# A change to a kernel

A Trainium2 kernel in raw Bass. Each change is traced through the code before it is run; then its result is given, and at the end why.

## The inputs

From the reference program:

~~~python
D_MODEL = 1024
BATCH = 1
SEQ = 256
DEPTH = 2
GRID_W = 64
CTX_LEN = 256
N_MIXERS = 3
D_FF = 4 * D_MODEL
DEEPNORM_ALPHA = (2 * DEPTH) ** 0.25
DEEPNORM_BETA = (8 * DEPTH) ** -0.25
LN_EPS = 1e-5
RMS_EPS = 1e-6
GLA_HEADS = 4
GLA_DK = D_MODEL // 2
GLA_DV = D_MODEL
GLA_HK = GLA_DK // GLA_HEADS
GLA_HV = GLA_DV // GLA_HEADS
GLA_RANK = 16
GLA_GATE_NORM = 16.0
GLA_CHUNK = 64
GLA_IN = 2 * GLA_DK + 2 * GLA_DV + 2 * GLA_RANK
SSD_DI = 2 * D_MODEL
SSD_HEADDIM = 64
SSD_HEADS = SSD_DI // SSD_HEADDIM
SSD_GROUPS = 8
SSD_REP = SSD_HEADS // SSD_GROUPS
SSD_STATE = 128
SSD_CONV = 5
SSD_CHUNK = 64
SSD_GN = SSD_GROUPS * SSD_STATE
SSD_CONV_DIM = SSD_DI + 2 * SSD_GN
SSD_IN = SSD_DI + SSD_CONV_DIM + 2 * SSD_HEADS
HY_ORDER = 2
HY_SHORT = 3
HY_EMB = 33
HY_FW = 64
HY_DECAY_TARGET = 1e-2
HY_FAST_DECAY = 0.3
HY_SLOW_DECAY = 1.5
HY_FILTER_GAIN = 0.05
HEAD_DIM = 64
ROPE_BASE = 10000.0
EPS = 1e-6
NEG_INF = -1e30
Q_BLOCK = 128
NA_HEADS = 8
NA_WIN_R = 8
NA_WIN_C = 16
def setup_inputs(seed=0):
    out = dict(first_inputs(seed))
    for name, value in second_inputs(seed + 1).items():
        if name != "x":
            out[name + "_2"] = value
    return out
def setup_inputs(seed=0):
    import zlib
    import numpy as np
    out = dict(_drawn_inputs(seed))
    spreads = {}
    factors = {'gla_b_a2': 5.122,
     'gla_norm': 8.0,
     'ssd_conv_b': 8.0,
     'ssd_d': 8.0,
     'ssd_norm': 8.0,
     'na_rpb_2': 8.0,
     'na_q_g_2': 8.0,
     'na_k_g_2': 8.0,
     'mla_cq_g_2': 8.0,
     'mla_ckv_g_2': 6.794,
     'mla_q_g_2': 8.0,
     'mla_k_g_2': 8.0,
     'diff_q_g_2': 8.0,
     'diff_k_g_2': 8.0,
     'diff_lk1_2': 5.045,
     'diff_lq2_2': 8.0,
     'diff_lk2_2': 3.063,
     'diff_subln_g_2': 3.768}
    for name, (base, spread) in spreads.items():
        noise = np.random.default_rng([zlib.crc32(name.encode()), seed]).standard_normal(out[name].shape)
        drawn = base * np.exp(spread * noise) if base else spread * noise
        out[name] = __import__('jax').numpy.asarray(drawn.astype(out[name].dtype))
    for name, factor in factors.items():
        out[name] = (out[name] * factor).astype(out[name].dtype)
    return out
~~~

## The kernel

This version passes the check below. Parts that the changes do not touch are left out, as marked.

~~~python
import math
from contextlib import ExitStack, contextmanager, nullcontext
import concourse.bass as bass
from concourse import mybir
from concourse.alu_op_type import AluOpType as ALU
F32 = mybir.dt.float32
F32R = mybir.dt.float32r
U8 = mybir.dt.uint8
ACT = mybir.ActivationFunctionType
AX_X = mybir.AxisListType.X
P = 128
D = 1024
KD = D // P
NCTX = 256
NLAT = 256
T = NCTX + NLAT
TT = T // P
CTX, LAT, ALL = (0, NCTX), (NCTX, T), (0, T)
ROW = 64
NCH = T // ROW
DEPTH = 2
# ... lines 22 to 24 left out
DFF = 4 * D
# ... lines 26 to 28 left out
SG, SREP, SHD, SN = 8, 4, 64, 128
SH = SG * SREP
SDI = SH * SHD
# ... lines 32 to 36 left out
MQK, MNOPE, MROPE = 96, 64, 32
# ... lines 38 to 46 left out
AHEAD = 3
# ... lines 48 to 52 left out
AM = 2 * SLOT // P
# ... lines 54 to 63 left out
    half = NCH // 2
# ... lines 65 to 89 left out
    def sem(self, name):
        name = SHARED.get(name, name)
        if name not in self.sems:
            self.sems[name] = self.ctx.enter_context(self.nc.semaphore(name))
            self.total[name] = self.base[name] = 0
        return self.sems[name]
    def tick(self, name, by=1):
        sem = self.sem(name)
        self.total[SHARED.get(name, name)] += by * self.times
        return sem
    def nth(self, name, n):
        self.sem(name)
        return self.base[SHARED.get(name, name)] + n
    def all(self, name):
        self.sem(name)
        return self.total[SHARED.get(name, name)]
# ... lines 106 to 115 left out
        for n, (src, kt, w) in enumerate(sources):
# ... lines 117 to 160 left out
    def stream(self, sp, phase, ahead=False):
# ... lines 162 to 179 left out
    def round_weights(self, act, upto):
        upto = min(upto, len(self.slots) - 1)
        for n in range(self.next_split["act"], upto + 1):
            if self.slots[n][3]:
                if self.round_nth[n] > RING:
                    name, count = self.split_release[self.round_nth[n] - 1 - RING]
                    act.wait_ge(self.sem(name), count)
                act.wait_ge(*self.weights_in(n))
                act.activation(self.high(self.whi_r, n), self.slot(n), ACT.Copy)\
                    .then_inc(self.tick("weights_rounded"), 1)
        self.next_split["act"] = max(self.next_split["act"], upto + 1)
    def split_weights(self, engine, name, upto):
        upto = min(upto, len(self.slots) - 1)
# ... lines 193 to 198 left out
    def last_slot(self, g):
        return self.tiles[g][0]
# ... lines 201 to 217 left out
        _, engine, nth = self.tiles[g]
# ... lines 219 to 332 left out
        b.psum = ctx.enter_context(nc.psum_tensor("psum", [P, 8, 512], F32))
# ... lines 334 to 339 left out
        b.H1 = b.sb(ctx, "h1", [P, KD, T])
# ... lines 341 to 372 left out
C_NORMG, C_SSDN, C_BADA2, C_GLAN, C_GLAB, C_CQG, C_CKVG, C_SUBLN = \
    (1, 0), (1, 16), (1, 32), (1, 80), (1, 82), (1, 90), (1, 96), (1, 100)
C_NAQ, C_NAK, C_DFQ, C_DFK, C_MLQ, C_MLK, C_LAM = (1, 102), (1, 104), (1, 106), (1, 108), (1, 110), (1, 112), (1, 114)
C_ADAB, C_DTB, C_ALOG = (2, 0), (2, 96), (2, 97)
C_CONVW = (3, 0)
def column(b, where, n, rows=P):
    t = where[0] + (where[1] + n) // P
    j = (where[1] + n) % P
    return b.cols[0:rows, t, j:j + 1]
# ... lines 382 to 412 left out
        half = DFF // 2
# ... lines 414 to 490 left out
    bias = b.cols[:, where[0], where[1] + m0:where[1] + m0 + AM].rearrange("p (q t) -> p q t", q=4)
# ... lines 492 to 504 left out
        elif not blk and vec in (2, 5):
# ... lines 506 to 568 left out
        src = self.b.psum[:, self.TURNED, :].rearrange("p (t v h w) -> p h t v w", t=4, v=2, h=2)
# ... lines 570 to 589 left out
        bias = b.cols[:, where[0], at:at + KD].rearrange("p (h t) -> p h t", h=2).unsqueeze(3).broadcast_to([P, 2, KD // 2, 2])
# ... lines 591 to 599 left out
        elif not blk and vec in (2, 5):
# ... lines 601 to 615 left out
        self.b, self.tok, self.rows, self.crow, self.room = b, tok, rows, crow, room
# ... lines 617 to 704 left out
        src = b.psum[:, self.TURNED[z], 0:2 * P].rearrange("p (t a c w) -> p a c t w", t=2, a=2, c=2)
        bias = b.cols[:, C_ADAB[0], C_ADAB[1]:C_ADAB[1] + 2 * KD]
# ... lines 707 to 778 left out
    def vector(self, dve):
        b = self.b
        for n in range(2 * KD):
            dve.wait_ge(b.sem("tile_turned"), b.nth("tile_turned", n + 1))
            dve.tensor_copy(self.tokens[n], b.psum[:, 5 + n % 3, 0:2 * P]).then_inc(b.tick("tile_copied"), 1)
        dve.wait_ge(b.sem("columns_turned"), b.nth("columns_turned", 1))
        dve.tensor_copy(b.cols[:, 4, :], b.psum[:, 3, 0:P])
        dve.tensor_copy(b.cols[:, 0:4, :], b.psum[:, 2, :].rearrange("p (a b) -> p a b", a=4))\
            .then_inc(b.tick("columns_copied"), 1)
        dve.wait_ge(b.sem("columns_copied"), b.nth("columns_copied", 1))
        scale = b.cols[:, C_ADAB[0], C_ADAB[1] + KD:C_ADAB[1] + 2 * KD]
        dve.tensor_scalar(scale, scale, 1.0, None, ALU.add).then_inc(b.tick("vectors_shifted"), 1)
        dve.wait_ge(b.sem("vectors_shifted"), b.nth("vectors_shifted", 1))
        self.finish(dve, 0)
# ... lines 793 to 821 left out
    src = b.bank(g)
    if rate is not None:
        src, (a, e) = rate[1], seg
# ... lines 825 to 855 left out
        half = self.n // 2
# ... lines 857 to 875 left out
    def scalar(self, act, m):
        b = self.b
        if m == 0:
            act.wait_ge(b.sem("mean_spread"), b.nth("mean_spread", 1))
            act.activation(self.shift[:], b.psum[:, self.SHIFT, 0:self.n], ACT.Copy, scale=1.0 / P)\
                .then_inc(b.tick("mean_copied"), 1)
        self.wait_tile(act, m)
        if m >= self.RING:
            act.wait_ge(b.sem("squares_summed"), b.nth("squares_summed", max(m - self.RING, 1)))
        act.activation(self.sq[:, m % self.RING, :], self.tile(m), ACT.Square).then_inc(b.tick("tile_squared"), 1)
# ... lines 886 to 980 left out
    def scalar(self, act, m):
        b = self.b
        super().scalar(act, m)
        if m >= self.RING:
            act.wait_ge(b.sem("weighed_added"), b.nth("weighed_added", max(m - self.RING, 1)))
        act.activation(self.weighed[:, m % self.RING, :], self.tile(m), ACT.Square, scale=column(b, C_LNG, self.w0 + m))\
            .then_inc(b.tick("tile_weighed"), 1)
# ... lines 988 to 1025 left out
    act.activation(x, x, ACT.Identity, bias=column(b, C_LNB, w), scale=column(b, C_LNG, w)).then_inc(b.tick("layer_normed"), 1)
# ... lines 1027 to 1259 left out
        tok = b.H2[:, :, NCTX:T].rearrange("p k (t f) -> p t k f", t=2)
# ... lines 1261 to 1490 left out
def gla_project(b, qT, kT, v, gate, cum, room):
    d = b.dram
    st = ExitStack()
    with st:
# ... lines 1495 to 1498 left out
        lx = b.sb(st, "gla_lx", [P, 2, T])
        le = b.sb(st, "gla_le", [P, 2, T])
# ... lines 1501 to 1505 left out
        with b.stage() as block:
            a0, _, at, _ = b.phases["gla_a"]
            q0, _, qt, _ = b.phases["gla_qk"]
# ... lines 1509 to 1533 left out
            def _(pe):
                front.tensor(pe)
                b.first_products_by_token(pe, "gla_v0", lambda k, j: front.beside(pe, k, j))
                def logits(n):
# ... lines 1538 to 1541 left out
                    if n >= 3:
                        pe.wait_ge(b.sem("logit_read"), b.nth("logit_read", n - 2))
                    pe.matmul(b.psum[:, 4 + n % 3, :], wa[:, z, h * GDK:(h + 1) * GDK], aT[:],
                                    start=True, stop=True).then_inc(b.tick("logit_ready"), 1)
# ... lines 1546 to 1573 left out
            def _(act):
# ... lines 1575 to 1582 left out
                def log_gate(n):
                    if n >= 2:
                        act.wait_ge(b.sem("gate_summed"), b.nth("gate_summed", n - 1))
                    act.wait_ge(b.sem("logit_ready"), b.nth("logit_ready", n + 1))
                    act.activation(lx[:, n % 2, :], b.psum[:, 4 + n % 3, :], ACT.Identity,
                                         bias=column(b, C_GLAB, n)).then_inc(b.tick("logit_read"), 1)
                    act.wait_ge(b.sem("logit_read"), b.nth("logit_read", n + 1))
                    for f, kw in ((ACT.Abs, {}), (ACT.Exp, {"scale": -1.0}), (ACT.Ln, {"bias": 1.0})):
                        src = lx if f == ACT.Abs else le
                        ins = act.activation(le[:, n % 2, :], src[:, n % 2, :], f, **kw)
                        if f == ACT.Ln:
                            ins.then_inc(b.tick("softplus_ready"), 1)
# ... lines 1595 to 1600 stand in the diff
                    act.activation(v[:, j, 0:512], b.bank(vt + j), ACT.Copy).then_inc(b.reads_out(vt + j), 1)
                b.round_weights(act, a0 + AHEAD)
                act.wait_ge(b.sem("product_done"), at + 1)
                act.activation(aT[:], b.bank(at)[0:2 * QUAD, :], ACT.Copy).then_inc(b.reads_out(at), 1)
                for s in range(2):
                    for j in range(4):
                        g = qt + 4 * s + j
                        b.round_weights(act, b.last_slot(g) + AHEAD)
                        act.wait_ge(b.sem("product_done"), g + 1)
                        dst = (qT, kT)[s][:, j, :]
                        act.activation(dst, b.bank(g), ACT.Copy, scale=GDK ** -0.5 if s == 0 else 1.0)\
# ... lines 1612 to 1618 stand in the diff
                    b.round_weights(act, b.last_slot(gt + m) + AHEAD)
                    act.wait_ge(b.sem("product_done"), gt + m + 1)
# ... lines 1621 to 1629 left out
            def _(dve):
# ... lines 1631 to 1653 left out
                def sum_gates(n):
                    z, h = n // GH, n % GH
                    dve.wait_ge(b.sem("softplus_ready"), b.nth("softplus_ready", n + 1))
                    dve.scalar_tensor_tensor(le[:, n % 2, :], lx[:, n % 2, :], 0.0, le[:, n % 2, :],
                                                       ALU.min, ALU.subtract).then_inc(b.tick("dve_step"), 1)
                    dve.wait_ge(b.sem("dve_step"), b.all("dve_step"))
# ... lines 1660 to 1665 left out
                    ins.then_inc(b.tick("gate_summed"), 1)
# ... lines 1667 to 1683 left out
def gla_core(b, qk, v, cum, oT, stat):
    d = b.dram
    qT, kT = qk[:, :, 0, :], qk[:, :, 1, :]
    INV = 1.0 / GATE_NORM
# ... lines 1688 to 1750 left out
                sp.wait_ge(b.sem("gate_summed"), b.nth("gate_summed", 0))
# ... lines 1752 to 1817 left out
                pe.wait_ge(b.sem("logit_read"), b.nth("logit_read", 0))
# ... lines 1819 to 2151 left out
def ssd_layer(b):
    st = ExitStack()
    with st:
        xs = b.sb(st, "ssd_x", [P, TT, SDI])
# ... lines 2156 to 2161 left out
        tok = b.sb(st, "ssd_tok", [P, 6, 2 * SH])
# ... lines 2163 to 2174 left out
def ssd_project(b, xs, bt, bT, cT, z, s, tok, dskip, rows, pick, unit, hide):
# ... lines 2176 to 2185 left out
    with st:
# ... lines 2187 to 2193 left out
        with b.stage() as block:
            x0, _, xt, xn = b.phases["ssd_xbc"]
# ... lines 2196 to 2227 left out
                pool.wait_ge(b.sem("cum_ready"), b.nth("cum_ready", 2))
# ... lines 2229 to 2234 left out
            def _(act):
                def step(*a, **k):
                    act.activation(*a, **k).then_inc(b.tick("act_step"), 1)
                    act.wait_ge(b.sem("act_step"), b.all("act_step"))
# ... lines 2239 to 2263 left out
                act.wait_ge(b.sem("cum_ready"), b.nth("cum_ready", 1))
# ... lines 2265 to 2274 left out
                for m in range(xn):
# ... lines 2276 to 2286 left out
                    if m == NB + 2:
                        act.wait_ge(b.sem("decays_turned"), b.nth("decays_turned", 1))
                        act.activation(tok[:].rearrange("p a r -> p (a r)"), b.psum[:, 4, 0:6 * R], ACT.Copy)\
                            .then_inc(b.tick("cum_ready"), 1)
            @block.vector
            def _(dve):
                def step(ins):
                    ins.then_inc(b.tick("dve_step"), 1)
                    dve.wait_ge(b.sem("dve_step"), b.all("dve_step"))
# ... lines 2296 to 2299 left out
                dve.wait_ge(b.sem("softplus_ready"), b.nth("softplus_ready", 1))
# ... lines 2301 to 2309 left out
                dve.wait_ge(b.sem("dve_step"), b.all("dve_step"))
# ... lines 2311 to 2318 left out
                dve.tensor_scalar(wt[r, 0:NCTX], cum[r, 0:NCTX], cum[r, 0:1], None, ALU.subtract)\
                    .then_inc(b.tick("cum_ready"), 1)
                def conv_tile(m):
                    dve.wait_ge(b.sem("product_done"), xt + m + 1)
                    if NC <= m < NB + NC:
                        dve.wait_ge(b.sem("tokens_turned"), b.nth("tokens_turned", m - NC + 1))
                    elif m >= NB + NC:
                        dve.wait_ge(b.sem("c_activated"), b.nth("c_activated", m - NC - NB + 1))
                    segs = 2 if m < NB else 1
                    c0 = T - segs * NLAT
                    src = b.bank(xt + m)[:, c0:T].rearrange("p (s t) -> p s t", s=segs)
                    dst = conv[:, m % NC, c0:T].rearrange("p (s t) -> p s t", s=segs)
                    def tap(k):
                        return column(b, C_CONVW, 32 * k + m)
                    mid = SCONV // 2
                    step(dve.tensor_scalar(dst, src, tap(mid), column(b, C_CONVB, m), ALU.mult, ALU.add))
                    for k in (0, 1, 3, 4):
                        off = k - mid
                        o, i = (slice(-off, NLAT), slice(0, NLAT + off)) if off < 0 else (slice(0, NLAT - off), slice(off, NLAT))
                        ins = dve.scalar_tensor_tensor(dst[:, :, o], src[:, :, i], tap(k), dst[:, :, o], ALU.mult, ALU.add)
                        if k < 4:
                            step(ins)
                        else:
                            ins.then_inc(b.reads_out(xt + m), 1)
                for m in range(4):
                    conv_tile(m)
                dve.wait_ge(b.sem("decay_factors"), b.nth("decay_factors", 1))
                dve.tensor_tensor(wt[:, 0:NCTX], wt[:, 0:NCTX], dt[:, 0:NCTX], ALU.mult)
# ... lines 2347 to 2354 stand in the diff
    NE = 3
# ... lines 2356 to 2358 left out
    psum = b.psum[:].rearrange("p b n -> p (b n)")
    def heads(ap):
        return ap.rearrange("p (h w) -> p h w", w=SHD)
# ... lines 2362 to 2364 left out
    with st:
        mixers = b.sb(st, "ssd_work", [P, NE * EW])
        square = b.H2[:, 0:4, 0:NCTX].rearrange("p (i n) t -> p i n t", i=2)
        work = mixers[:, 0:4 * SDI].rearrange("p (a n) -> p a n", a=4)
# ... lines 2369 to 2379 left out
        with b.stage() as block:
# ... lines 2381 to 2384 left out
            def _(pe):
                def weighted(z, t, g):
# ... lines 2387 to 2399 stand in the diff
                        for t in range(2):
                            ins = pe.matmul(late(z)[:, g // 2, HW * (g % 2):HW * (g % 2) + HW], bt[:, t, g * SN:(g + 1) * SN],
# ... lines 2402 to 2404 left out
                def part_of(n):
                    z, t, half = n // 4, n // 2 % 2, n % 2
                    pe.wait_ge(b.sem("state_copied"), b.nth("state_copied", 3 + half if n < 2 else 4))
# ... lines 2408 to 2424 left out
                def segment(g, r, z):
                    u = g * UNITS + 2 * r + z
                    h = z * SH + g * SREP + r
                    if u >= SEGS:
                        pe.wait_ge(b.sem("decayed"), b.nth("decayed", u - SEGS + 1))
                    else:
                        pe.wait_ge(b.sem("state_copied"), b.nth("state_copied", 3 + u // 2))
                    o = b.psum[:, u % SEGS, 0:3 * P]
                    pe.matmul(o, pick_r[:, h:h + 1].broadcast_to([P, P]), rows_r, start=True, stop=False,
                              skip_group_check=True)
                    pe.matmul(o.rearrange("p (a t) -> p a t", t=P)[:, 0:3:2, :], unit_r,
                              hide_r[:, z, :].unsqueeze(1).broadcast_to([P, 2, P]), start=False, stop=True,
                              skip_group_check=True).then_inc(b.tick("row_spread"), 1)
# ... lines 2438 to 2466 left out
                states(0, 0)
# ... lines 2468 to 2477 stand in the diff
                    for z in range(2):
                        segment(2, r, z)
# ... lines 2480 to 2503 left out
            def _(act):
# ... lines 2505 to 2509 left out
                def copy_state(i):
                    act.wait_ge(b.sem("state_made"), b.nth("state_made", i + 1))
                    z, a = 1 - i // 2, i % 2 * SDI // 2
                    act.activation(s[:, z, a:a + SDI // 2], psum[:, z * SDI + a:z * SDI + a + SDI // 2], ACT.Copy)\
                        .then_inc(b.tick("state_copied"), 1)
                def squares(g):
                    act.wait_ge(b.sem("mixed_gated"), b.nth("mixed_gated", g + 1))
                    if g >= 3:
# ... lines 2518 to 2524 stand in the diff
                        act.wait_ge(b.sem("mixed"), b.nth("mixed", g - NE + 1))
# ... lines 2526 to 2533 stand in the diff
                            act.wait_ge(b.sem("row_spread"), b.nth("row_spread", u + 1))
                            act.activation(main(g)[:, r, z, :], b.psum[:, u % SEGS, 0:NLAT], ACT.Exp, bias=tok[:, z, h:h + 1])
                            act.activation(extra(g)[:, r, 1 - z, :], b.psum[:, u % SEGS, NLAT:3 * P], ACT.Exp,
                                           bias=tok[:, 1 - z, h:h + 1]).then_inc(b.tick("decayed"), 1)
                    if g == SG - 1:
# ... lines 2539 to 2543 left out
            def _(pool):
                def skip(t):
                    pool.tensor_tensor(heads(y[:, t, :]), heads(xs[:, 2 + t, :]), spread(dskip[:]), ALU.mult)\
                        .then_inc(b.tick("skip_ready"), 1)
                pool.wait_ge(b.sem("scan_constants_in"), b.all("scan_constants_in"))
                pool.wait_ge(b.sem("product_done"), sum(b.phases["ssd_xbc"][2:]))
                for z in (1, 0):
                    h0 = z * SH + SH // 2
# ... lines 2552 to 2558 stand in the diff
                skip(1)
                b.split_weights(pool, "pool", b.phases["ssd_out"][0] + 1)
                pool.wait_ge(b.sem("vectors_copied"), b.nth("vectors_copied", 1))
                ada_finish(b, pool, 8, vec)
            @block.vector
# ... lines 2564 to 2573 stand in the diff
                    z, t, half = n // 4, n // 2 % 2, n % 2
                    dve.wait_ge(b.sem("part_made"), b.nth("part_made", n + 1))
                    if n >= 2:
                        dve.wait_ge(b.sem("part_added"), b.nth("part_added", n - 1))
                    share = part[:, 4 * half:4 * half + 4, :]
                    h0 = z * SH + half * SH // 2
                    dve.tensor_tensor(quarters(share), quarters(b.psum[:, 4 + 2 * half:6 + 2 * half, :]
                                                                .rearrange("p b (i n) -> p (b i) n", i=2)),
                                      tok[:, 2 + t, h0:h0 + SH // 2].rearrange("p (k h) -> p k h", k=4).unsqueeze(3)
                                      .broadcast_to([P, 4, SREP, SHD]), ALU.mult).then_inc(b.tick("part_scaled"), 1)
# ... lines 2584 to 2615 left out
def ssd_out(b, y, yh, yl, power):
# ... lines 2617 to 2619 left out
    with st:
# ... lines 2621 to 2626 left out
        with b.stage() as block:
# ... lines 2628 to 2658 left out
            def _(act):
# ... lines 2660 to 2680 left out
                last = b.last_slot(wt + wn - 1)
# ... lines 2682 to 2707 left out
def attention_layer(b, l, out):
    last = l == DEPTH - 1
    seg = LAT if last else ALL
    st = ExitStack()
    with st:
        o = b.sb(st, "att_o", [P, 3, BW // P, T])
        with ExitStack() as heads:
# ... lines 2715 to 2721 left out
            with ExitStack() as latent:
                at = b.nc.sbuf_base
                n = {"q": qk, "k": b.sb(latent, "mla_k", [P, MLH, T]), "v": m["v"], "z": o[:, 1], "spare": o[:, 2, 0:2]}
                with ExitStack() as ranks:
# ... lines 2726 to 2733 left out
                    ahead = MixAhead(b, l, seg)
# ... lines 2735 to 2820 left out
def deviation_for_norm(b, act, n, rstd, rows, cols, width):
# ... lines 2822 to 2825 left out
    act.activation(rstd[0:rows, n % 2, 0:w], b.psum[0:rows, 4 + n % 2, 0:w], ACT.Sqrt,
                         bias=b.eps[0:rows, 1:2], scale=1.0 / width).then_inc(b.tick("deviation_ready"), 1)
def scale_for_norm(b, dve, n, x, rstd, rows, cols, gain):
# ... lines 2829 to 2832 left out
    dve.wait_ge(b.sem("dve_step"), b.all("dve_step"))
# ... lines 2834 to 2840 left out
def mix_for_rope(b, dve, n, x, tmp, cos, sin, bank=None):
# ... lines 2842 to 2846 left out
    dve.wait_ge(b.sem("dve_step"), b.all("dve_step"))
    dve.wait_ge(b.sem("turned_taken"), b.nth("turned_taken", n + 1))
    dve.tensor_tensor(x, x, t, ALU.add).then_inc(b.tick("roped"), 1)
def project_heads(b, l, kind, seg, m):
# ... lines 2851 to 2854 left out
    with st:
# ... lines 2856 to 2869 left out
        with b.stage() as block:
            q0, _, qt, _ = b.phases[f"{kind}_qk{l}"]
# ... lines 2872 to 2874 left out
            def _(sp):
# ... lines 2876 to 2879 left out
                for x in ("qk", "v", "z"):
                    if x == "v" and not rope:
                        sp.wait_ge(b.sem("input_split"), b.nth("input_split", 0))
                        sp.dma_start(m["mask"], d["c_na_mask"]).then_inc(b.tick("mask_in", 16), 16)
                        for a in range(2):
                            sp.dma_start(b.H1[:, a, NCTX:T], d["na_bias"][l, a, 0:P, :]).then_inc(b.tick(f"bias_in_{a}", 16), 16)
                    b.stream(sp, f"{kind}_{x}{l}")
            @block.gpsimd
            def _(pool):
                for n in range(8):
                    b.split_weights(pool, "pool", q0 + n + AHEAD)
# ... lines 2891 to 2897 stand in the diff
                        pool.wait_ge(b.sem(f"bias_in_{a}"), b.nth(f"bias_in_{a}", 16))
# ... lines 2899 to 2933 left out
            def _(act):
                b.round_weights(act, q0 + 1)
                for n in range(8):
                    b.round_weights(act, b.last_slot(qt + n) + AHEAD)
                    if n or not joint:
                        act.wait_ge(b.sem("product_done"), qt + n + 1)
                        act.activation(tile(n), b.bank(qt + n)[:, cols[n][0]:cols[n][1]], ACT.Copy)\
                            .then_inc(b.reads_out(qt + n), 1)
# ... lines 2942 to 2957 left out
                if rope:
                    act.wait_ge(b.sem("lam_sums"), b.nth("lam_sums", 1))
                    act.activation(b.lam[:, l, 0:2], b.psum[:, 4, 0:2], ACT.Exp).then_inc(b.tick("lam_exps"), 1)
# ... lines 2961 to 2985 left out
def project_latent(b, l, seg, m, c):
# ... lines 2987 to 2996 left out
    N = len(units)
# ... lines 2998 to 3000 left out
    with st:
# ... lines 3002 to 3027 left out
        with b.stage() as block:
# ... lines 3029 to 3127 left out
                m["ahead"].tensor(pe)
# ... lines 3129 to 3131 left out
            def _(act):
# ... lines 3133 to 3148 left out
                def deviation(u):
# ... lines 3150 to 3154 left out
                    act.activation(dev[:, u, 0, :], ss[:, u, :], ACT.Sqrt,
                                   bias=rate[:, 0, j:j + 1] if kind == "q" else b.eps[:, 1:2], scale=1.0 / MQK)\
# ... lines 3157 to 3270 left out
def fill_marks(N, steps, first):
    return [first + (steps - first) * n // (N - 1) for n in range(N)]
def attend_pairs(b, l, r, m, last, fill):
    d = b.dram
    near = r == 0
    scale = (64 if near else MQK) ** -0.5
    PAIRS = 4
    groups = [(seg, t) for seg in ((LAT,) if last else (LAT, CTX)) for t in range(2)]
    units = [(gq, p) for gq in range(len(groups)) for p in range(PAIRS)]
    N = len(units)
    NEAR = 2 * PAIRS if near else 0
# ... lines 3282 to 3289 stand in the diff
        prob = b.sb(st, "prob", [P, 2, 2, T])
        probT = m["spare"] if r else b.sb(st, "probT", [P, 2, T])
# ... lines 3292 to 3298 stand in the diff
        def operand(x, p, a, cols):
            return x[0:MQK, 2 * p + a, cols] if r == 1 else x[64 * a:64 * a + 64, p, cols]
        def qcols(gq):
            seg, t = groups[gq]
            return slice(seg[0] + t * P, seg[0] + (t + 1) * P)
        def start(n):
            return marks[n - 1] if n else 0
        with b.stage() as block:
            @block.sync
            def _(sp):
# ... lines 3309 to 3330 stand in the diff
                    mask_bias(1)
                for n in range(N):
                    fill.pool_lead(pool, start(n))
                    if n + 2 < NEAR:
                        mask_bias(n + 2)
                    fill.pool(pool, start(n), marks[n])
                b.split_weights(pool, "pool", fill.end - 1 + AHEAD)
            @block.tensor
            def _(pe):
# ... lines 3340 to 3346 stand in the diff
                            .then_inc(b.tick("scores_ready"), 1)
# ... lines 3348 to 3370 left out
                def steps(a, e):
# ... lines 3372 to 3397 left out
            def _(act):
# ... lines 3399 to 3414 left out
                if near:
                    act.wait_ge(b.sem("normed"), b.nth("normed", 0))
                fill.scalar_first(act)
# ... lines 3418 to 3427 stand in the diff
                    dve.wait_ge(b.sem("bias_cleared"), b.nth("bias_cleared", 0))
                def maxima(n):
                    for a in range(2):
                        dve.wait_ge(b.sem("scores_ready"), b.nth("scores_ready", 2 * n + a + 1))
                        if n:
                            dve.wait_ge(b.sem("prob_ready"), b.nth("prob_ready", 2 * n + a - 1))
# ... lines 3434 to 3440 stand in the diff
                        if n < NEAR:
                            dve.wait_ge(b.sem("scores_biased"), b.nth("scores_biased", 2 * n + a + 1))
                            src = biased[:, a, :]
# ... lines 3444 to 3448 left out
                def normalise(n):
# ... lines 3450 to 3452 left out
                    dve.wait_ge(b.sem("dve_step"), b.all("dve_step"))
# ... lines 3454 to 3461 left out
                fill.vector_first(dve)
# ... lines 3463 to 3470 stand in the diff
                    b.split_weights(dve, "dve", fill.lead(start(n)))
                    if n:
# ... lines 3473 to 3479 stand in the diff
        self.b, self.l, self.seg, self.z = b, l, seg, z
# ... lines 3481 to 3483 left out
        self.steps = self.count * KD
# ... lines 3485 to 3488 left out
    def lead(self, at):
# ... lines 3490 to 3529 left out
    def scalar(self, act, a, e):
        b = self.b
        for j in self.finished(a, e):
            g, (c0, c1) = self.t0 + j, self.cols[j]
            act.wait_ge(b.sem("product_done"), g + 1)
            src = b.bank(g)
            if j < 5:
                (hi, _), i, _ = self.rank[j]
                if j >= 2:
                    act.wait_ge(b.sem("square_added"), b.nth("square_added", j - 1))
                act.activation(self.sq[:, j % 2, c0:c1], src[:, c0:c1], ACT.Square).then_inc(b.tick("squared"), 1)
                act.activation(hi[:].bitcast(F32R)[:, i, c0:c1], src[:, c0:c1], ACT.Copy, scale=self.gain(j))\
                    .then_inc(b.tick("rank_rounded"), 1)
            elif j == 5:
                ins = act.activation(self.kr, src[0:2 * QUAD, :], ACT.Copy)
            else:
                ins = act.activation(self.z[:, j - 6, c0:c1], src[:, c0:c1], ACT.Silu)
            if j >= 5:
                ins.then_inc(b.reads_out(g), 1)
            if j == 7:
                act.wait_ge(b.sem("square_added"), b.nth("square_added", 5))
                act.activation(self.rate[:, 1, :], b.psum[:, 3, TT:2 * TT], ACT.Sqrt, bias=b.eps[:, 1:2], scale=1.0 / KVL)\
                    .then_inc(b.tick("deviation_ready"), 1)
            b.round_weights(act, self.s0 + j + 1 + AHEAD)
# ... lines 3554 to 3557 left out
    def vector(self, dve, a, e):
        b = self.b
        for j in self.finished(a, e):
            if j < 5:
                g, (c0, c1) = self.t0 + j, self.cols[j]
                (hi, lo), i, _ = self.rank[j]
                dve.wait_ge(b.sem("rank_rounded"), b.nth("rank_rounded", j + 1))
                dve.scalar_tensor_tensor(lo[:].bitcast(F32R)[:, i, c0:c1], b.bank(g)[:, c0:c1], self.gain(j), hi[:, i, c0:c1],
                                         ALU.mult, ALU.subtract).then_inc(b.reads_out(g), 1)
            if j == 7:
                t = self.seg[0] // P
                dve.wait_ge(b.sem("deviation_ready"), b.nth("deviation_ready", 1))
                dve.tensor_scalar(self.rate[:, 0, t:TT], b.psum[:, 3, t:TT], RMS_EPS / QL, RMS_EPS ** 2, ALU.mult, ALU.add)
                dve.reciprocal(self.rate[:, 1, :], self.rate[:, 1, :]).then_inc(b.tick("rates_ready"), 1)
# ... lines 3572 to 3583 left out
        self.steps = 5 if l else 3
# ... lines 3585 to 3590 left out
class MixFill:
    def __init__(self, b, st, l, r, seg, o, begun=0):
        self.b, self.l, self.r, self.seg, self.o, self.y = b, l, r, seg, o, b.H1
        self.begun = begun
# ... lines 3595 to 3597 left out
        self.steps = self.ends[-1]
# ... lines 3599 to 3605 left out
    def lead(self, at):
# ... lines 3607 to 3611 left out
        return mix_tensor(self.b, pe, self.l, self.r, self.seg, self.oh_r, self.ol_r, 1, begun=self.begun)
# ... lines 3613 to 3615 left out
    def scalar(self, act, a, e):
        for t in self.finished(a, e):
            if t == 4 and not self.r:
                act.wait_ge(self.b.sem("branch_split"), self.b.nth("branch_split", 1))
            mix_scalar(self.b, act, self.l, self.r, t, self.seg, self.sig)
# ... lines 3621 to 3624 left out
    def vector(self, dve, a, e):
        for t in self.finished(a, e):
            mix_vector(self.b, dve, self.l, self.r, t, self.seg, self.sig, self.y, self.tmp, 0)
# ... lines 3628 to 3638 left out
    act.activation(x, x, ACT.Sqrt, bias=b.eps[:, 1:2], scale=1.0 / P).then_inc(b.tick("deviation_ready"), 1)
def mix_tensor(b, pe, l, r, seg, oh_r, ol_r, nth, tiles=range(2 * KD), begun=0):
# ... lines 3641 to 3699 left out
def attend_maps(b, l, m, last, fill):
    scale = 64 ** -0.5
    groups = [(s, t) for s in ((LAT,) if last else (LAT, CTX)) for t in range(2)]
    units = [(gq, h) for gq in range(len(groups)) for h in range(DFH)]
# ... lines 3704 to 3710 stand in the diff
    def keys(n):
        return T if groups[units[n][0]][0] == LAT else NCTX
    def qcols(gq):
        s, t = groups[gq]
        return slice(s[0] + t * P, s[0] + (t + 1) * P)
    def start(n):
        return marks[n - 1] if n else 0
    def middle(n):
        return (start(n) + marks[n]) // 2 if n == N - 1 else marks[n]
    st = ExitStack()
    with st:
# ... lines 3722 to 3728 left out
        with b.stage() as block:
# ... lines 3730 to 3733 left out
            def _(pe):
# ... lines 3735 to 3771 left out
                def steps(a, e):
# ... lines 3773 to 3797 left out
            def _(act):
                def exps(n):
                    for a in range(2):
# ... lines 3801 to 3803 left out
                        act.activation(prob[:, n % 2, a, 0:keys(n)], b.psum[:, SCORE[a], 0:keys(n)], ACT.Exp,
                                       bias=top[:, n % 2, a, 1:2], scale=scale, accum_out=den[:, n % 2, a:a + 1])\
# ... lines 3806 to 3814 left out
                exps(0)
# ... lines 3816 to 3827 stand in the diff
            def _(pool):
                fill.pool(pool, 0, fill.steps)
            @block.vector
            def _(dve):
# ... lines 3832 to 3842 left out
                def combine(n):
# ... lines 3844 to 3847 left out
                    dve.wait_ge(b.sem("dve_step"), b.all("dve_step"))
                    dve.tensor_scalar(p1, p1, x[:, 1:2], b.lam[:, l, 2:3], ALU.mult, ALU.mult).then_inc(b.tick("dve_step"), 1)
                    dve.wait_ge(b.sem("dve_step"), b.all("dve_step"))
                    dve.scalar_tensor_tensor(p0, p0, x[:, 0:1], p1, ALU.mult, ALU.add).then_inc(b.tick("maps_combined"), 1)
                def finish(gq):
# ... lines 3853 to 3858 left out
                    dve.wait_ge(b.sem("dve_step"), b.all("dve_step"))
                    dve.reduce_sum(ss[:, gq, :], sq[:], AX_X).then_inc(b.tick("squares_summed"), 1)
                def subnorm(gq):
# ... lines 3862 to 3864 left out
                    dve.wait_ge(b.sem("dve_step"), b.all("dve_step"))
# ... lines 3866 to 3901 left out
def merge(b, l, seg, o, out):
# ... lines 3903 to 3905 left out
    with st:
# ... lines 3907 to 3917 left out
        else:
            final = b.sb(st, "final", [P, KD, NLAT])
            tok = b.sb(st, "out_tokens", [P, 2, D])
# ... lines 3921 to 4071 left out
        tok = b.sb(st, "out_tokens", [P, 2, D])
# ... lines 4073 to 4130 left out
    near = (pos[None, :] >= start[:, None]) & (pos[None, :] < start[:, None] + 16)
# ... lines 4132 to 4173 left out
~~~

## The check

Each version is built for the chip and then run in the instruction-level simulator with its race detector on. The run must end, and the outputs must be finite and agree with the reference within bounds. A version can fail by a data race, a semaphore race, a deadlock, NaN or inf, wrong values, a read of memory that it has not written, or a refusal by the build. The simulator fills memory that was never written with NaN and refuses most reads of bytes that still belong to an earlier tile.

## Change 1, to the kernel above

~~~diff
--- before.py
+++ after.py
@@ -1595,6 +1595,24 @@
                         else:
                             ins.then_inc(b.tick("act_step"), 1)
                             act.wait_ge(b.sem("act_step"), b.all("act_step"))
+                def log_pair(n, upto):
+                    for i in (n, n + 1):
+                        act.wait_ge(b.sem("gate_summed"), b.nth("gate_summed", i - 1))
+                        act.wait_ge(b.sem("logit_ready"), b.nth("logit_ready", i + 1))
+                        act.activation(lx[:, i % 2, :], b.psum[:, 4 + i % 3, :], ACT.Identity,
+                                       bias=column(b, C_GLAB, i)).then_inc(b.tick("logit_read"), 1)
+                    b.round_weights(act, upto)
+                    for i in (n, n + 1):
+                        act.wait_ge(b.sem("logit_read"), b.nth("logit_read", i + 1))
+                        act.activation(le[:, i % 2, :], lx[:, i % 2, :], ACT.Abs).then_inc(b.tick("act_step"), 1)
+                    act.wait_ge(b.sem("act_step"), b.all("act_step"))
+                    for i in (n, n + 1):
+                        act.activation(le[:, i % 2, :], le[:, i % 2, :], ACT.Exp, scale=-1.0).then_inc(b.tick("act_step"), 1)
+                    act.wait_ge(b.sem("act_step"), b.all("act_step"))
+                    for i in (n, n + 1):
+                        act.activation(le[:, i % 2, :], le[:, i % 2, :], ACT.Ln, bias=1.0)\
+                            .then_inc(b.tick("softplus_ready"), 1)
+                    b.round_weights(act, upto + 1)
                 for j in range(TT):
                     b.round_weights(act, b.last_slot(vt + j) + AHEAD)
                     act.wait_ge(b.sem("product_done"), vt + j + 1)
@@ -1612,7 +1630,9 @@
                             .then_inc(b.reads_out(g), 1)
                     if s == 0:
                         vectors.copy_sums(act, 0)
-                    for n in range(4 * s, 4 * s + 4):
+                    if s:
+                        log_pair(4, b.last_slot(qt + 7) + AHEAD + 1)
+                    for n in range(6 if s else 0, 4 * s + 4):
                         log_gate(n)
                         b.round_weights(act, b.last_slot(qt + 4 * s + 3) + AHEAD + n % 4 + 1)
                 for m in range(KD):
@@ -2347,8 +2367,13 @@
                 dve.tensor_tensor(kb, kb, cum[:, lat], ALU.subtract)
                 dve.tensor_tensor(rows_r[R:P, :], raw[:, 0:3 * P], rows[0:R, :], ALU.subtract)\
                     .then_inc(b.tick("decays_ready"), 1)
-                for m in range(4, xn):
+                for m in range(4, xn - 1):
                     conv_tile(m)
+                dve.wait_ge(b.sem("cum_ready"), b.nth("cum_ready", 2))
+                dve.tensor_tensor(s[:, 0, SDI // 2:].rearrange("p (h w) -> p h w", w=SHD),
+                                  xs[:, 0, SDI // 2:].rearrange("p (h w) -> p h w", w=SHD),
+                                  tok[:, 4, SH + SH // 2:2 * SH].unsqueeze(2).broadcast_to([P, SH // 2, SHD]), ALU.mult)                    .then_inc(b.tick("weighted_dve"), 1)
+                conv_tile(xn - 1)
 def ssd_core(b, xs, bt, bT, cT, y, gates, s, tok, dskip, rows, pick, unit, hide, power):
     HW = SREP * SHD
     UNITS = 2 * SREP
@@ -2387,13 +2412,13 @@
                     if z and g < SG // 2:
                         return part[:, 4 * t + g, :]
                     if z and t == 0:
-                        return work[:, 0, (g - SG // 2) * HW:(g - SG // 2 + 1) * HW]
+                        return s[:, 0, g * HW:(g + 1) * HW]
                     return work[:, (0 if z else 2) + t, g * HW:(g + 1) * HW]
                 def states(z, half):
                     if z and not half:
                         pe.wait_ge(b.sem("weighted_pool"), b.nth("weighted_pool", 0))
                     else:
-                        pe.wait_ge(b.sem("weighted_dve"), b.nth("weighted_dve", 1 if z else 2 + half))
+                        pe.wait_ge(b.sem("weighted_dve"), b.nth("weighted_dve", 0 if z else 1 + half))
                         other = "weighted_pool" if half else "weighted_act"
                         pe.wait_ge(b.sem(other), b.nth(other, 1 if z or not half else 2))
                     for g in range(half * SG // 2, (half + 1) * SG // 2):
@@ -2468,10 +2493,11 @@
                 states(0, 1)
                 segment(0, 0, 0)
                 segment(0, 0, 1)
-                segment(0, 1, 0)
-                segment(0, 1, 1)
                 for n in range(8):
                     part_of(n)
+                    if n == 0:
+                        segment(0, 1, 0)
+                        segment(0, 1, 1)
                     segment(n // 4 + (n % 4 + 2) // 4, (n + 2) % 4, 0)
                     segment(n // 4 + (n % 4 + 2) // 4, (n + 2) % 4, 1)
                 for r in range(2, SREP):
@@ -2518,7 +2544,7 @@
                         act.wait_ge(b.sem("power_added"), b.nth("power_added", g - 2))
                     o = power if g == 0 else square[:, g % 2]
                     act.activation(o[:], y[:, :, g * 2 * P:(g + 1) * 2 * P], ACT.Square).then_inc(b.tick("mixed_squared"), 1)
-                for i in range(3):
+                for i in range(4):
                     copy_state(i)
                 for g in range(SG):
                     if g >= NE:
@@ -2526,8 +2552,6 @@
                     if g > NE:
                         squares(g - NE - 1)
                     for r in range(SREP):
-                        if g == 0 and r == 1:
-                            copy_state(3)
                         for z in range(2):
                             u = g * UNITS + 2 * r + z
                             h = z * SH + g * SREP + r
@@ -2552,7 +2576,7 @@
                     pool.tensor_tensor(heads(work[:, 1 if z else 3, SDI // 2:]), heads(xs[:, 1, SDI // 2:]),
                                        tok[:, 5, h0:h0 + SH // 2].unsqueeze(2).broadcast_to([P, SH // 2, SHD]), ALU.mult)\
                         .then_inc(b.tick("weighted_pool"), 1)
-                pool.wait_ge(b.sem("weighted_dve"), b.nth("weighted_dve", 3))
+                pool.wait_ge(b.sem("weighted_dve"), b.nth("weighted_dve", 2))
                 pool.wait_ge(b.sem("weighted_pool"), b.nth("weighted_pool", 2))
                 skip(0)
                 pool.wait_ge(b.sem("weighted_act"), b.nth("weighted_act", 1))
@@ -2564,10 +2588,9 @@
             def _(dve):
                 dve.wait_ge(b.sem("cum_ready"), b.nth("cum_ready", 0))
                 dve.wait_ge(b.sem("c_activated"), b.nth("c_activated", -1))
-                for z, half in ((1, 1), (0, 0), (0, 1)):
-                    c, h0 = slice(half * SDI // 2, (half + 1) * SDI // 2), z * SH + half * SH // 2
-                    o = work[:, 0, 0:SDI // 2] if z else work[:, 2, c]
-                    dve.tensor_tensor(heads(o), heads(xs[:, 0, c]),
+                for half in range(2):
+                    c, h0 = slice(half * SDI // 2, (half + 1) * SDI // 2), half * SH // 2
+                    dve.tensor_tensor(heads(work[:, 2, c]), heads(xs[:, 0, c]),
                                       tok[:, 4, h0:h0 + SH // 2].unsqueeze(2).broadcast_to([P, SH // 2, SHD]), ALU.mult)\
                         .then_inc(b.tick("weighted_dve"), 1)
                 for n in range(8):
@@ -2891,7 +2914,8 @@
                     square_for_norm(b, pool, n, qt + n, tile(n), sq, P, cols[n])
                 if not rope:
                     pool.wait_ge(b.sem("input_split"), b.nth("input_split", 0))
-                    pool.memset(b.H1[:, 0:2, 0:NCTX], 0.0).then_inc(b.tick("bias_cleared"), 1)
+                    pool.memset(b.H1[:, 0:2, 0:NCTX], 0.0)
+                    pool.memset(b.H1[:, 4:6, 0:NCTX], 0.0).then_inc(b.tick("bias_cleared"), 1)
                     pool.wait_ge(b.sem("mask_in"), b.nth("mask_in", 16))
                     for a in range(2):
                         x = b.H1[:, a, NCTX:T]
@@ -3282,8 +3306,9 @@
     S = fill.steps // N
     begun = 0 if near else fill.begun
     early = 0 if near else 8 if last else begun + S // 2
-    lead = S + (2 if last and not near else S // 2) + begun
-    marks = fill_marks(N, fill.steps, S + S // 2 + (0 if last else 3) + begun)
+    lead = 2 * KD if last and not near else S + S // 2 + begun
+    marks = fill_marks(N, fill.steps, lead + KD if last else S + S // 2 + 3 + begun)
+    ahead = lead if last else 0
     OUT, SCORE, TURNED = 0, (4, 5), (6, 7)
     st = ExitStack()
     with st:
@@ -3292,7 +3317,7 @@
         top = b.small[:, 0:8].rearrange("p (n a q) -> p n a q", n=2, a=2)
         den = b.small[:, 8:12].rearrange("p (n a) -> p n a", n=2)
         if near:
-            bias, biased = b.H1[:, 0:2, :], b.H1[:, 2:4, :]
+            bias, biased = (b.H1[:, 0:2, :], b.H1[:, 4:6, :]), b.H1[:, 2:4, :]
             mask = m["mask"]
         def keys(n):
             return T if groups[units[n][0]][0] == LAT else NCTX
@@ -3309,22 +3334,24 @@
                 def bring_bias(n):
                     gq, p = units[n]
                     for a in range(2):
-                        sp.wait_ge(b.sem("scores_biased"), b.nth("scores_biased", 2 * n + a - 1))
-                        sp.dma_start(bias[:, a, NCTX:T], d["na_bias"][l, 2 * p + a, gq * P:(gq + 1) * P, :])\
+                        if n >= 2:
+                            sp.wait_ge(b.sem("scores_biased"), b.nth("scores_biased", 2 * n + a - 3))
+                        sp.dma_start(bias[n % 2][:, a, NCTX:T], d["na_bias"][l, 2 * p + a, gq * P:(gq + 1) * P, :])\
                             .then_inc(b.tick(f"bias_in_{a}", 16), 16)
                 if near:
                     bring_bias(1)
+                    bring_bias(2)
                 for n in range(N):
                     b.load(sp, min(fill.lead(start(n)), fill.end - 1) + RAW)
-                    if n + 2 < NEAR:
-                        bring_bias(n + 2)
+                    if n + 3 < NEAR:
+                        bring_bias(n + 3)
                 b.load(sp, fill.end + RAW - 1)
             @block.gpsimd
             def _(pool):
                 def mask_bias(n):
                     for a in range(2):
                         pool.wait_ge(b.sem(f"bias_in_{a}"), b.nth(f"bias_in_{a}", 16 * n))
-                        x = bias[:, a, NCTX:T]
+                        x = bias[n % 2][:, a, NCTX:T]
                         pool.tensor_tensor(x, x, mask, ALU.add).then_inc(b.tick("bias_ready"), 1)
                 fill.pool_first(pool)
                 if near:
@@ -3340,7 +3367,9 @@
                 def scores(n):
                     gq, p = units[n]
                     for a in range(2):
-                        if n:
+                        if 0 < n <= NEAR:
+                            pe.wait_ge(b.sem("scores_biased"), b.nth("scores_biased", 2 * n + a - 1))
+                        elif n:
                             pe.wait_ge(b.sem("prob_ready"), b.nth("prob_ready", 2 * n + a - 1))
                         pe.matmul(b.psum[:, SCORE[a], 0:keys(n)], operand(m["q"], p, a, qcols(gq)),
                                   operand(m["k"], p, a, slice(0, keys(n))), start=True, stop=True)\
@@ -3418,10 +3447,12 @@
                 exps(0)
                 for n in range(N):
                     b.round_weights(act, fill.lead(start(n)))
+                    if n == 0:
+                        fill.scalar(act, 0, ahead)
                     if n + 1 < N:
                         exps(n + 1)
                     copy(n)
-                    fill.scalar(act, start(n), marks[n])
+                    fill.scalar(act, start(n) if n else ahead, marks[n])
             @block.vector
             def _(dve):
                 if near:
@@ -3434,7 +3465,7 @@
                         src = b.psum[:, SCORE[a], 0:keys(n)]
                         if n < NEAR:
                             dve.wait_ge(b.sem("bias_ready"), b.nth("bias_ready", 2 * n + a - 1))
-                            dve.scalar_tensor_tensor(biased[:, a, :], src, scale, bias[:, a, :], ALU.mult, ALU.add)\
+                            dve.scalar_tensor_tensor(biased[:, a, :], src, scale, bias[n % 2][:, a, :], ALU.mult, ALU.add)\
                                 .then_inc(b.tick("scores_biased"), 1)
                     for a in range(2):
                         src = b.psum[:, SCORE[a], 0:keys(n)]
@@ -3463,8 +3494,9 @@
                 maxima(0)
                 fill.vector_second(dve)
                 normalise(0)
-                if last:
+                if last and not near:
                     b.split_weights(dve, "dve", fill.s0 + 2)
+                fill.vector(dve, 0, ahead)
                 for n in range(N):
                     if n + 1 < N:
                         maxima(n + 1)
@@ -3473,7 +3505,7 @@
                         gate(n - 1)
                     if n + 1 < N:
                         normalise(n + 1)
-                    fill.vector(dve, start(n), marks[n])
+                    fill.vector(dve, start(n) if n else ahead, marks[n])
                 gate(N - 1)
 class LatentFill:
     def __init__(self, b, st, l, seg, c, z):
@@ -3704,7 +3736,8 @@
     N = len(units)
     S = fill.steps // N
     early, lead = S // 2, min(S + S // 2, 2 * KD)
-    marks = [min(S * n + S + S // 2, fill.steps) for n in range(N)]
+    marks = fill_marks(N, fill.steps, lead + (KD if last else 5))
+    ahead = lead if last else 0
     SCORE, TURNED, OUT, FLIPPED = (4, 5), 6, 7, 0
     def flipped(gq):
         return FLIPPED if gq < len(groups) - 1 else SCORE[0]
@@ -3816,12 +3849,14 @@
                 for n in range(N):
                     gq, h = units[n]
                     b.round_weights(act, fill.lead(start(n)))
+                    if n == 0:
+                        fill.scalar(act, 0, ahead)
                     if n + 1 < N:
                         exps(n + 1)
                     copy(n)
                     if gq and h == 1:
                         deviation(b, act, gq - 1, ss)
-                    fill.scalar(act, start(n), middle(n))
+                    fill.scalar(act, start(n) if n else ahead, middle(n))
                 deviation(b, act, len(groups) - 1, ss)
                 fill.scalar(act, middle(N - 1), marks[N - 1])
             @block.gpsimd
~~~

### Trace

1. The hunks in order.
- gla_project adds `log_pair`, used for n = 4, 5: `lx`, `le`, PSUM banks 5 and 6, and `gate_summed`, `logit_ready`, `logit_read`, `act_step`, `softplus_ready`.
- ssd_project adds a VectorE product into `s[:, 0, SDI // 2:]`, ticking `weighted_dve`.
- ssd_core reads that half through `weighted`, lowers the `weighted_dve` counts, moves two segments, copies four states first, and drops one DVE product.
- project_heads clears `H1[:, 4:6, 0:NCTX]`.
- attend_pairs double-buffers `bias` in H1 0:2 and 4:6 and runs its DMAs one unit further ahead. It also changes `lead`, `marks`, `ahead`, the `scores` wait, one split and the fill order.
- attend_maps changes `marks` and adds `ahead` on ScalarE.

2. `log_pair(4, ...)`. i = 4 waits `gate_summed` 3, the sum of n = 2, which last used slot 0. i = 5 waits 4, the sum of n = 3, slot 1. Logits 4 and 5 lie in banks 5 and 6. Both `logit_read` ticks are waited on before Abs, and `act_step` is waited on in full before Exp and again before Ln. The Ln ticks come in order, 5 then 6. `sum_gates` reads and rewrites only its own slot, after its `softplus_ready`.

Could the wait for logit 5 before the next rounding close a cycle? Weights were already rounded to `last_slot(qt+7) + AHEAD`, three slots on. The place of logit 5 among the products is left out. No cycle shows.

3. ssd_project. Are `tok` and `xs` ready? `tok` is written by the ScalarE copy that makes the second `cum_ready`, and DVE waits `nth("cum_ready", 2)`. The writer of `xs` is left out.

Can that wait hang? ScalarE makes the tick at `m == NB + 2` from `decays_turned`, which rests on `decays_ready`; DVE issued that before the loop over conv tiles. At the wait, tiles through xn-2 are done, and only the last tile is held back. No cycle is printed. Earlier uses of `s` in this stage are left out.

4. ssd_core. `weighted(1, 0, g)` for g = 4..7 now reads `s[:, 0, 1024:2048]`, which is exactly the half written. The tick came a stage earlier, so `nth("weighted_dve", 0)` covers it. `states(0, 0)` waits 1 and `states(0, 1)` waits 2, matching two DVE ticks in this stage; Pool's 3 becomes 2 for the same reason.

Does `copy_state(3)` overwrite that half too soon? It has z = 0, a = 1024 and waits `state_made` 4. The matmuls that read the old contents come earlier on PE, and the Trainium skill's TensorE page says MATMULs start and complete in program order. The write is ordered.

5. Segments. `segment(0,0,*)` has u = 0, 1, waits `state_copied` 3 and 4..., computed as `3 + u // 2`: both wait 3. They write banks 0 and 1, which `copy_state(2)` read. u = 2 waits 4 and writes bank 2, read by `copy_state(3)`. The first value jotted in this step, "3 and 4", holds only across u = 1 and u = 2. `part_of(0)` waits 3 and uses only the first half of `s`; it now goes before u = 2, 3. The tick order of `row_spread` stays 0,1,2,3,4. u = 4 waits for `decayed` only if SEGS is 4, and ScalarE reaches that after four copies that depend only on states already issued. It closes.

6. project_heads. The second memset carries the only increment. Each Q7 core works through Pool instructions in its own order, so the tick of the second, which needs all eight cores, follows the first. DVE reads columns 0:NCTX of both pairs after `bias_cleared`. Whether anything else lies in H1 4:6 during this layer is left out.

7. Bias slots. Unit 0 sits in H1 0:2, unit 1 in 4:6, unit 2 in 0:2. `bring_bias(2)` waits `2 * n + a - 3` = 1 + a, which is unit 0's bias read. `bring_bias(3)` waits 3 + a, unit 1's. So overwriting a slot is ordered. `mask_bias(n)` and `maxima(n)` use the same `n % 2`.

8. Does each wait on `bias_in_{a}` still name its own DMA? Each DMA does `.then_inc(b.tick(f"bias_in_{a}", 16), 16)`, one semaphore per a, not per slot. Pool waits `b.nth(f"bias_in_{a}", 16 * n)`: 16 for unit 1, 32 for unit 2.

On SP, `bring_bias(1)` now has no wait at all, as n < 2. `bring_bias(2)` waits only `scores_biased` 1 + a. That tick comes from `maxima(0)`, which needs `scores_ready` 1, 2 and `bias_ready` at base - 1 + a, all settled without unit 1's bias. Nothing on SP or DVE waits for unit 1's DMA to land.

So unit 1's and unit 2's DMAs for one a can be in flight together on one semaphore. With DMA 1 at 10 engine increments and DMA 2 at 6, the value is 16 and Pool's wait for unit 1 passes. The Trainium skill's DMA page describes exactly this: the wait can pass before the earlier DMA has landed, and completion is not FIFO per issuing engine. Sharing SP's queue therefore does not order them.

In the old text the second DMA waited `2 * n + a - 1` = 3 + a, unit 1's biasing, which follows `bias_ready` and so DMA 1's full arrival. That link is gone. A middle trip repeats it: `bring_bias(5)` waits unit 3 biased, while unit 4's DMA may be outstanding and Pool waits 64 for it.

The consequence is a wait that different increments can meet, and behind it Pool adding the mask to bytes still arriving in H1 4:6.

9. `scores` wait. For n = 1, `scores_biased` 1 + a says DVE has read bank 4 + a. n = 8 waits 15 + a, unit 7, the last biased one. `biased` itself is still guarded by `prob_ready` in `maxima`. Good.

10. `ahead`. For the last layer DVE and ScalarE finish fill tiles before unit 1's maxima and exps. If PE's steps up to `lead` come before it needs unit 0's copied probabilities, no cycle arises; those PE lines are left out. The dropped split for `near` also turns on unseen earlier splits of slots `s0` to `s0 + 2`. In attend_maps only ScalarE moves earlier; DVE's part there is unprinted. These remain possible hangs, not shown ones.

11. Weighing: the gate and state-space hunks close on printed counts, apart from unseen aliases. The fault shown is step 8: two DMAs per a outstanding on `bias_in_{a}`, with a wait for the first that the second can help meet. It exists at the first near attention stage. The forecast is a semaphore race reported there, with a data race on the bias as its consequence and a hang from the fill order as a lesser possibility.

Verdict before the run: it fails with a semaphore race (chance of passing: 14 in 100).

### Result

The version failed with a semaphore race.

~~~text
SemaphoreRace: SP (I-14539) increments semaphore 231:bias_in_0 from 32 to 48 and is not ordered after Pool (I-14587)'s wait for it >= 32, which can be met by SP (I-14536) (incremented it to 32) and also by this update: on hardware the wait may pass after either.
~~~

## Trying a fix

Step 8 found this. The message's layer has base 16: SP (I-14536) is unit 1's DMA reaching 32, SP (I-14539) unit 2's reaching 48, Pool (I-14587) unit 1's wait. `bring_bias` must await the preceding DMA's full count before issuing another, for every later unit; this needs no new semaphore.

~~~diff
--- before.py
+++ after.py
@@ -3337,4 +3337,5 @@
                         if n >= 2:
                             sp.wait_ge(b.sem("scores_biased"), b.nth("scores_biased", 2 * n + a - 3))
+                            sp.wait_ge(b.sem(f"bias_in_{a}"), b.nth(f"bias_in_{a}", 16 * (n - 1)))
                         sp.dma_start(bias[n % 2][:, a, NCTX:T], d["na_bias"][l, 2 * p + a, gq * P:(gq + 1) * P, :])\
                             .then_inc(b.tick(f"bias_in_{a}", 16), 16)
~~~

DMA n on each semaphore now follows a wait for 16 * (n - 1), exactly the increments that Pool's wait for unit n - 1 counts, so it cannot help meet that wait. The two bias slots and the issue before unit n - 1 is biased remain. The new wait rests only on a DMA already issued, so it closes no cycle. The main risk is a hidden hang or race from the unseen `ahead` fill order. Chance of passing: 76 in 100.

The patched version passed the check.

The run confirms that the added wait in `bring_bias` removes the race and shows no second fault; the patched version was not run on a chip. The patch cures the fault. It gives up the overlap of two DMAs of one `a`, and SP's later loads also queue behind the wait. A semaphore per slot and `a`, raised in `bring_bias` and awaited in `mask_bias`, is another place to mend.

## Why change 1 failed

The deciding rule is the one behind the message: an increment that a `wait_ge` does not count, but that could let it pass before the increments that it counts have landed, must be ordered after that wait, or after the increments that it counted. The Trainium skill's DMA page agrees that two DMAs in flight on one semaphore can fill a count early, and it reports stale reads on trn2. Before the change, waiting for the preceding unit's biasing, which follows Pool's wait, protected these lines.

The trace in hindsight. The forecast was right, and step 8 decided it.

Its "the value is 16" counts from the base; the semaphore holds 32 then. Its "Nothing on SP or DVE waits for unit 1's DMA to land" is true only up to the issue of unit 2's DMA: `maxima(1)` on DVE waits `bias_ready`, which follows Pool's wait for that landing.

Step 5's "only if SEGS is 4" is too narrow: u = 4 waits for any SEGS of 4 or less, by `u >= SEGS`; SEGS is not printed. Step 2's "Both `logit_read` ticks are waited on before Abs" holds only for each Abs and its own tick: the Abs of i = 4 is issued before the wait for the tick of i = 5, which is harmless as they use different slots.

Steps 2, 3, 4, 5, 6 and 10 leaned on left-out lines: the place of logit 5, what makes `decays_turned`, that PE issues the states of z = 1 before `states(0, 0)`, which half of `s` `part_of` reads, other users of H1 4:6, and PE's fill steps. The patched version keeps all those hunks, so the hangs that step 10 left open do not occur in the simulator.

To carry over. When a change lets the next DMA start before the previous one has landed, as double-buffering its target often does, check whether both raise one semaphore. If they do, a wait for the first alone can be filled in part by the second, even from one issuing queue, unless the second is ordered after that wait or after the increments that it counts.
